# A change to a kernel

A Trainium2 kernel in raw Bass. Each change is traced through the code before it is run; then its result is given, and at the end why.

## The inputs

From the reference program:

~~~python
D_MODEL = 1024
BATCH = 1
SEQ = 256
DEPTH = 2
GRID_W = 64
CTX_LEN = 256
NORM_EPS = 1e-6
ROPE_BASE = 10000.0
DEEPNORM_ALPHA = (2.0 * DEPTH) ** 0.25
DEEPNORM_BETA = (8.0 * DEPTH) ** -0.25
MLA_HEADS = 8
MLA_Q_LORA = 256
MLA_KV_LORA = 128
MLA_NOPE = 64
MLA_ROPE = 32
MLA_V = 64
MLA_SCALE = (MLA_NOPE + MLA_ROPE) ** -0.5
DN_HEADS = 8
DN_HEAD_DIM = 64
DN_WIDTH = DN_HEADS * DN_HEAD_DIM
DN_CONV = 5
DN_CHUNK = 64
GQA_HEADS = 8
GQA_KV_HEADS = 2
GQA_GROUP = GQA_HEADS // GQA_KV_HEADS
GQA_HEAD_DIM = 64
GQA_SCALE = GQA_HEAD_DIM ** -0.5
WINDOW = 128
Q_BLOCK = 128
N_EXPERTS = 64
TOP_K = 8
N_GROUPS = 8
TOPK_GROUPS = 4
EXPERT_DIM = 256
SHARED_DIM = 256
ROUTED_SCALE = 2.5
EXPERT_BLOCK = 128
IN_SIZES = (MLA_Q_LORA, MLA_KV_LORA, MLA_ROPE,
            3 * DN_WIDTH, 2 * DN_HEADS, 2 * DN_HEADS, DN_WIDTH,
            GQA_HEADS * GQA_HEAD_DIM, GQA_KV_HEADS * GQA_HEAD_DIM, GQA_KV_HEADS * GQA_HEAD_DIM,
            3 * D_MODEL)
D_IN = sum(IN_SIZES)
~~~

The reference program's inputs, by name, type and shape:

~~~text
x: float32 [1, 256, 1024]
c: float32 [1, 1024]
ctx: float32 [1, 256, 1024]
c_ctx: float32 [1024]
w_ada: float32 [2, 1024, 6144]
b_ada: float32 [2, 6144]
w_in: float32 [2, 1024, 6336]
mla_q_norm: float32 [2, 256]
mla_kv_norm: float32 [2, 128]
w_uq: float32 [2, 256, 768]
w_ukv: float32 [2, 128, 1024]
dn_conv: float32 [2, 5, 1536]
dn_a_log: float32 [2, 2, 8]
dn_dt_bias: float32 [2, 2, 8]
dn_norm: float32 [2, 64]
gqa_sink: float32 [2, 8]
w_o_mla: float32 [2, 512, 1024]
w_o_dn: float32 [2, 512, 1024]
w_o_gqa: float32 [2, 512, 1024]
w_out: float32 [2, 1024, 1024]
ln1_g: float32 [2, 1024]
ln1_b: float32 [2, 1024]
w_router: float32 [2, 1024, 64]
router_bias: float32 [2, 64]
w_exp_gate: float32 [2, 64, 1024, 256]
w_exp_up: float32 [2, 64, 1024, 256]
w_exp_down: float32 [2, 64, 256, 1024]
w_sh_gate: float32 [2, 1024, 256]
w_sh_up: float32 [2, 1024, 256]
w_sh_down: float32 [2, 256, 1024]
ln2_g: float32 [2, 1024]
ln2_b: float32 [2, 1024]
~~~

## The kernel

This version passes the check below. Parts that the changes do not touch are left out, as marked.

~~~python
from contextlib import ExitStack
import numpy as np
import concourse.bass as bass
from concourse import mybir
F32 = mybir.dt.float32
I32 = mybir.dt.int32
ALU = mybir.AluOpType
ACT = mybir.ActivationFunctionType
AX = mybir.AxisListType
P = 128
D = 1024
KT = D // P
DEPTH = 2
SEG = 256
T = 2 * SEG
NT = T // P
EPS = 1e-6
ALPHA = (2.0 * DEPTH) ** 0.25
GRID_W = 64
Q_LORA, KV_LORA = 256, 128
H = 8
NOPE, ROPE, HD = 64, 32, 64
# ... lines 23 to 28 left out
CH = 64
DW = H * HD
NE, TOPK, NG, TOPG = 64, 8, 8, 4
FE = 256
# ... lines 33 to 46 stand in the diff
MASKED = -1e30
C_DQKV, C_AB, C_GATES = 416, 1952, 3264
ZCH = [(0, 0, 416), (1952, 416, 512), (2464, 928, 512), (2976, 1440, 288)]
ZW = 1728
Z_CQ, Z_CKV, Z_KR, Z_A, Z_B, Z_DZ, Z_GQ, Z_GK, Z_GV = 0, 256, 384, 416, 432, 448, 960, 1472, 1600
LEVELS = 6
# ... lines 53 to 58 stand in the diff
    parts = {}
    parts["ident"] = np.eye(P)
# ... lines 61 to 91 left out
    parts["iota"] = np.tile(i[None, :], (P, 1))
    parts["first32"] = i[:, None] % 32 == 0
    parts["halfid"] = 2 * FAR + i[:, None] // CAP
# ... lines 95 to 111 stand in the diff
        cols += v.shape[1]
    return np.concatenate([np.asarray(v, np.float32) for v in parts.values()], 1), at
# ... lines 114 to 118 left out
    def add(self, ins):
        ins.then_inc(self.sem, 1)
        self.n += 1
    def sync(self):
        self.eng.wait_ge(self.sem, self.n)
    def run(self, ins):
        self.add(ins)
        self.sync()
def trunk(nc, a, out, depth=DEPTH):
    with ExitStack() as ctx:
        def sb(name, shape, dt=F32):
            return ctx.enter_context(nc.sbuf_tensor(name, shape, dt))
# ... lines 131 to 136 left out
        def own_sem(name):
            return ctx.enter_context(nc.semaphore(name))
        X = sb("X", [P, NT, D])
        UT = sb("UT", [P, KT, T])
        CB = sb("CB", [P, NCONST])
        BIG = sb("BIG", [P, 27904 + 3 * 4096])
        AR = BIG[:, 0:27904]
# ... lines 144 to 152 stand in the diff
        PS = ctx.enter_context(nc.psum_tensor("PS", [P, 8, 512], F32))
        mod_d = nc.dram_tensor("mod_d", [DEPTH, 2, 6 * D], F32).ap()
        u_d = nc.dram_tensor("u_d", [T, D], F32).ap()
        y_d = nc.dram_tensor("y_d", [TOPK * T, D], F32).ap()
        blk_d = nc.dram_tensor("blk_d", [2 * P, 1], I32).ap()
        def cst(name):
            o, n = CAT[name]
            return CB[:, o:o + n]
        ident = cst("ident")
# ... lines 162 to 168 left out
        def sm(off, *dims):
            n = int(np.prod(dims))
            v = SM[:, off:off + n]
            if len(dims) == 1:
                return v
            names = "abcde"[:len(dims)]
            return v.rearrange(f"p ({' '.join(names)}) -> p {' '.join(names)}", **{c: k for c, k in zip(names[1:], dims[1:])})
# ... lines 176 to 227 left out
        s_shared = [own_sem(f"s_shared{i}") for i in range(4)]
# ... lines 229 to 231 left out
        SHARED_DOWN = CB[:, P:P + 2 * D].rearrange("p (k n) -> p k n", k=2)
        def load_router_and_down(e, l):
            e.dma_start(SHARED_DOWN, a["w_sh_down"][l].rearrange("(k p) n -> p k n", p=P)).then_inc(s_shared[3], 16)
            e.dma_start(ROUTER, a["w_router"][l].rearrange("(k p) n -> p k n", p=P)).then_inc(s_shared[0], 16)
        def load_shared(e, l):
# ... lines 237 to 242 stand in the diff
        moe = {}
        later = {}
# ... lines 245 to 283 left out
        KEPT_UNITS = (4, 4)
# ... lines 285 to 304 left out
        def stage_start():
# ... lines 306 to 324 left out
            def pe(e):
# ... lines 326 to 351 left out
                m.then_inc(s_rt, 1)
# ... lines 353 to 358 stand in the diff
                    e.tensor_tensor(row[:, i], PS[:, 4 + i % 2, 0:P], row[:, i], ALU.add).then_inc(s_ev, 1)
# ... lines 360 to 379 left out
        OT = [ar(ZW * NT, 4, T), ar(ZW * NT + 2048, 4, T), ar(ZW * NT + 4096, 4, T)]
        O_MLA, O_GQA, _ = OT
# ... lines 382 to 791 left out
        def half(c):
            return slice(64 * c, 64 * c + 64)
# ... lines 794 to 1069 left out
        def stage_dn_scan(l, t0):
# ... lines 1071 to 1082 left out
            R = (ar(4096, 2, 2, 4, CH), ar(5120, 2, 2, 4, CH))
# ... lines 1084 to 1094 left out
            TT = spare(1024, 2, 2, 4, CH)
# ... lines 1096 to 1541 left out
        def root(e, i, s_var, s_std):
            e.wait_ge(s_var, i + 1)
            e.activation(sm(32 + i, 1), sm(17 + 4 * i, 1), ACT.Sqrt).then_inc(s_std, 1)
# ... lines 1545 to 1551 left out
        def stage_merge(l, t0):
# ... lines 1553 to 1586 left out
                            mat, o = (cst("ident"), o_tile(t, c)) if which == 0 else (cst("rev"), o_tile(BACK[t], 1 - c))
# ... lines 1588 to 1659 left out
            def act(e, ch):
# ... lines 1661 to 1664 left out
                for i, t in enumerate(tiles):
# ... lines 1666 to 1671 stand in the diff
                    e.wait_ge(s_ss, i // 2 + 1)
# ... lines 1673 to 1709 left out
            def tail_over(e):
                e.wait_ge(s_tp, 2 * nt)
# ... lines 1712 to 1717 stand in the diff
                def by_head(v):
# ... lines 1719 to 1787 left out
            def pool(e, ch):
                for i in range(KT, 3 * KT):
                    e.wait_ge(s_tm, i + 1)
                    if i >= 2 * KT:
# ... lines 1792 to 1797 stand in the diff
                        e.wait_ge(s_ud[i % 2], 16 * (i // 2))
                    e.tensor_copy(up[:, i % 2, :].rearrange("p (k q) -> p k q", k=KT), u[:, i % 2, :].rearrange("p (q k) -> p k q", k=KT)).then_inc(s_up, 1)
# ... lines 1800 to 1802 left out
        DEST = ar(R0, NT, NE)
# ... lines 1804 to 1806 left out
        XG = ar(M0, 2, D)
        BASE = ar(M0 + 7300, NBASE * 3)
        def stage_route(l, t0):
# ... lines 1810 to 1816 left out
            W, RM, TW = (ar(M0 + 7500 + 256 * i, NT, NE) for i in range(3))
# ... lines 1818 to 1842 left out
            def act(e, ch):
                e.wait_ge(s_lt, 1)
                e.activation(SC[:, t0:NT].rearrange("p (h c) n -> p h c n", h=2), PS[:, 0, 256:256 + nh].rearrange("p (c h n) -> p h c n", h=2, n=NE), ACT.Sigmoid).then_inc(s_sc, 1)
                def gated(i):
                    e.wait_ge(s_gp, i + 1)
                    if i >= 2:
                        e.wait_ge(s_h, i - 1)
# ... lines 1850 to 1861 stand in the diff
                        e.wait_ge(s_bi, 1)
# ... lines 1863 to 1876 stand in the diff
                later["tail_over", l](e)
# ... lines 1878 to 1903 left out
            def pe(e):
# ... lines 1905 to 1921 left out
                def turned_inputs(i):
# ... lines 1923 to 1925 left out
                    for k in range(2):
                        m = e.transpose(PS[:, 2, k * P:(k + 1) * P], HS[:, i % 2, k * P:(k + 1) * P], ident)
# ... lines 1928 to 1938 stand in the diff
                wd = SHARED_DOWN if last else slot(("rsd", l), 0, 2, D)
                if last:
                    e.wait_ge(s_shared[0], 16)
                    e.wait_ge(s_shared[3], 16)
# ... lines 1943 to 1952 left out
                if t0:
# ... lines 1954 to 1959 left out
                    first_rows(e, 0)
# ... lines 1961 to 1966 stand in the diff
                    out(0, 0)
# ... lines 1968 to 1979 left out
                    out(3, 0)
# ... lines 1981 to 1990 stand in the diff
                    for t in tiles:
                        ch.add(e.tensor_tensor_scan(RM[:, t, :], ones, MK[:, t, :], 0.0, ALU.mult, ALU.add))
                    ch.sync()
# ... lines 1994 to 1999 stand in the diff
                    ch.run(e.tensor_tensor(DU[:, R], pos[:, :, 0:FIXED], tb(cst("placefix"), FIXED), ALU.add))
# ... lines 2001 to 2013 left out
                    ch.run(e.scalar_tensor_tensor(out=LEFT, in0=kind(0), scalar=-float(ENTRY), in1=CNT, op0=ALU.mult, op1=ALU.add))
# ... lines 2015 to 2024 stand in the diff
                        ch.run(e.tensor_scalar(GRP2[:, c], CUMG, v12[:, c:c + 1], None, ALU.is_le))
# ... lines 2026 to 2046 left out
                    own = DEST[:, R, 0:FIXED]
                    ch.add(e.tensor_tensor(DU[:, R], DU[:, R], own, ALU.subtract))
                    ch.run(e.tensor_tensor(DF[:, R], pos[:, :, 0:FIXED], tb(cst("rowsfix")[:, 0:FIXED], FIXED), ALU.is_le))
# ... lines 2050 to 2060 stand in the diff
                e.wait_ge(s_b, 16)
# ... lines 2062 to 2095 left out
                ch.run(e.tensor_tensor(CUM[:, R], CUM[:, R], NGT[:, R].rearrange("p (t o) -> p t o", o=1).broadcast_to([P, nt, NE]), ALU.is_le))
# ... lines 2097 to 2104 stand in the diff
                e.wait_ge(s_ps if t0 else s_ct, 1)
# ... lines 2106 to 2123 left out
                    ch.run(e.tensor_scalar(T64[:, 0:TURNS[t0 > 0]], cst("iota")[:, 0:TURNS[t0 > 0]], be, None, ALU.is_lt))
# ... lines 2125 to 2170 left out
            def weights_of_sum(e, ch):
                R = slice(t0, NT)
# ... lines 2173 to 2176 left out
                for k in range(TOPK):
                    ch.run(e.scalar_tensor_tensor(out=TW[:, R], in0=RM[:, R], scalar=float(k + 1), in1=W[:, R], op0=ALU.is_equal, op1=ALU.mult))
# ... lines 2179 to 2184 stand in the diff
        def expert_slots():
            return BIG[:, 27904 - 2 * 6144:27904 + 2 * 6144].rearrange("p (s n) -> p s n", s=SLOTS)
        def stage_experts(l, t0):
            m_ = moe[l] = {k: [sem(f"s_moe_{k}{q}") for q in range(2)] for k in MOE} | moe_dma[l]
# ... lines 2189 to 2194 left out
            XT = free[:, 0:2048].rearrange("p (q k n) -> p q k n", q=2, k=KT)
# ... lines 2196 to 2198 left out
            HT = ar(M0 + 3072, 2, 2 * P)
            OH = ar(M0 + 3584, NT, P)
            ROWS = ar(M0 + 4608, 2, P)
            DC = ar(M0 + 4864, NT)
# ... lines 2203 to 2208 stand in the diff
            slot_of = [j % SLOTS for j in entry_of]
            def parts_of(b):
# ... lines 2211 to 2225 stand in the diff
                return D // parts_of(b)
            def strip(b, g):
                return slice(g * slots_of(b), (g + 1) * slots_of(b))
            def s(name, q):
                return m_[name][q]
            def pairs(e):
                return e.value_load(NPAIR[0:1, 0:1], min_val=1, max_val=TURNS[l])
            def upto(i, b, first=1):
                return i * (nb // 2) + (b // 2 + first)
# ... lines 2235 to 2239 left out
            def scatter(e, b):
                q, h = b % 2, parts_of(b)
                e.indirect_dma_start(out=y_d.rearrange("t (h n) -> (t h) n", h=h), out_offset=bass.IndirectOffsetOnAxis(ap=IXS[:, q:q + 1], axis=0),
# ... lines 2243 to 2251 stand in the diff
            m_["first_gathers"] = first_gathers
            m_["over"] = lambda e: e.wait_ge(s_over, 1)
            def first_rows(e, b):
                e.wait_ge(s("oh", b % 2), upto(0, b))
# ... lines 2256 to 2259 left out
            def pool(e, ch):
# ... lines 2261 to 2263 left out
                with e.Fori(0, pairs(e)) as i:
                    for b in range(nb + 1):
                        if b < nb:
# ... lines 2267 to 2273 stand in the diff
            def transposes(e, b):
                q = b % 2
                for k in range(width_of(b) // P):
                    mm = e.transpose(rows_in(b)[:, k * P:(k + 1) * P], XG[:, q, k * P:(k + 1) * P], ident)
# ... lines 2278 to 2283 stand in the diff
            def hidden(e, b):
                q, sl, per = b % 2, slot_of[b], width_of(b) // P
                step = parts_of(b) // 2
                for k in range(KT):
                    if not step:
                        w = W[:, sl, 0:2 * KT * FE].rearrange("p (g n) -> p g n", g=2)[:, :, k * FE:(k + 1) * FE]
                        mm = e.matmul(PS[:, 2 + q, :].rearrange("p (g n) -> p g n", g=2), XT[:, q, k, :], w, start=k == 0, stop=k == KT - 1)
                        continue
# ... lines 2292 to 2304 stand in the diff
                        for c in range(2):
                            w = 4096 + k * D + c * 512
                            mm = e.matmul(PS[:, 5 + c, :], HT[:, q, k * P:(k + 1) * P], W[:, sl, w:w + 512], start=k == 0, stop=k == 1)
# ... lines 2308 to 2320 stand in the diff
                    m_["first_rows"](e, 2)
                with e.Fori(0, pairs(e)) as i:
                    for b in range(nb):
# ... lines 2324 to 2327 left out
                        e.wait_ge(s("h", q), upto(i, b))
                        hidden(e, b)
                        e.wait_ge(s("xg", 1 - q), upto(i, b + 1) * 16)
# ... lines 2331 to 2348 stand in the diff
                    e.activation(XT[:, q, 0:per], rows_in(b).rearrange("p (k n) -> p k n", k=per), ACT.Copy).then_inc(s("xt", q), 1)
                e.wait_ge(s("tr", 0), 1)
                turned_rows(0)
# ... lines 2352 to 2357 stand in the diff
                        e.wait_ge(s("gu", q), upto(i, b, nb // 2 + 2))
                        e.wait_ge(s("h", q), upto(i, b))
                        _, gated, gate, _ = gating(b)
                        e.activation(gated, gate, ACT.Silu).then_inc(s("sg", q), 1)
                        e.wait_ge(s("tr", 1 - q), upto(i, b + 1))
                        e.wait_ge(s("gu", 1 - q), upto(i, b - 1, nb // 2 + 2))
# ... lines 2364 to 2381 stand in the diff
                e.wait_ge(s_own, own + 2)
                for t in tiles:
                    mm = e.tensor_scalar(OH[:, t, 0:n], cst("iota")[:, 0:n], DC[:, t:t + 1], RC[:, t:t + 1], ALU.is_equal, ALU.mult)
                mm.then_inc(s_own, 1)
                e.wait_ge(s_own, own + 3)
                e.tensor_reduce(ROWS[:, q, 0:n], OH[:, t0:NT, 0:n].rearrange("p t n -> p n t"), AX.X, ALU.add).then_inc(s("oh", q), 1)
            def expert_of(e, entry):
                x = e.value_load(EXPERT[0:1, bass.ds(entry, 1)], min_val=0, max_val=NE - 1)
# ... lines 2390 to 2395 stand in the diff
                    e.tensor_scalar(IXV[:, col:col + 1], PS[:, 7, 0:1], cst("halfid"), None, ALU.add).then_inc(s_own, 1)
                else:
                    e.tensor_scalar(IXV[:, col:col + 1], PS[:, 7, 0:1], 2.0, cst("quarterid"), ALU.mult, ALU.add).then_inc(s_own, 1)
# ... lines 2399 to 2410 stand in the diff
                    one_hot(e, b, dest, cst("blkfix")[:, b:b + 1], slice(j, j + 1), own_of_one_hot[b])
# ... lines 2412 to 2424 left out
            def dve(e, ch):
                def places(i, b):
                    q = b % 2
                    e.wait_ge(s("sc", q), upto(i, b) * 16)
                    e.tensor_copy(IXS[:, q:q + 1], IXV[:, b:b + 1]).then_inc(s_own, 1)
                def results(i, b):
# ... lines 2431 to 2437 stand in the diff
                        own = i * (5 * nb) + (16 + 5 * b - (b > 0))
                        one_hot(e, b + 3, DEST, BASE[:, bass.ds(i * nb + b + 3, 1)], expert_of(e, (i + (b + 3) // nb) * entries + entry_of[(b + 3) % nb]), own)
                        e.wait_ge(s("sg", q), upto(i, b))
# ... lines 2441 to 2459 left out
        def load_expert(sp, l, sl, x, hidden_done=lambda: None, down_done=lambda: None):
# ... lines 2461 to 2502 left out
        def stage_combine(l, t0):
# ... lines 2504 to 2518 left out
            def diagonals(e, i):
                if i >= 3:
                    e.wait_ge(s_sm, (per - 1) * (i - 2))
                for k in range(KV, TOPK):
# ... lines 2523 to 2528 stand in the diff
                for j, nm_ in enumerate(("ln2_g", "ln2_b")):
                    e.dma_start(LNB[:, j, :], a[nm_][l:l + 1, :].broadcast_to([P, D])).then_inc(s_ld, 16)
# ... lines 2531 to 2536 stand in the diff
            def sp(e):
# ... lines 2538 to 2737 left out
~~~

## The check

Each version is built for the chip and then run in the instruction-level simulator with its race detector on. The run must end, and the outputs must be finite and agree with the reference within bounds. A version can fail by a data race, a semaphore race, a deadlock, NaN or inf, wrong values, a read of memory that it has not written, or a refusal by the build. The simulator fills memory that was never written with NaN and refuses most reads of bytes that still belong to an earlier tile.

## Change 1, to the kernel above

~~~diff
--- before.py
+++ after.py
@@ -33,14 +33,12 @@
 ROUTED_SCALE = 2.5
 CAP = 64
 SLOTS = 4
-TURNS = (32, 17)
+TURNS = (32, 16)
 NBASE = TURNS[0] * 2 + 2
 UNIT = 32
-UNITS = ((4, 2, 4, 2), (2, 2, 4, 2, 1, 4, 1, 1))
+UNITS = ((4, 2, 4, 2), (2, 2, 4, 2, 1, 2, 1, 1) * 2)
 ENTRY = 4 * UNIT
 FIXED = 4
-RANK_A = (2, 3, 0, 4, 5, 1, 6, 7)
-RANK_B = (-2, -3, -1, -4, -4, -1, -4, -4)
 FIXED_RANK = 256
 AFTER_A = 1 << 17
 FAR = 1 << 14
@@ -53,6 +51,13 @@
 def blocks_of_turn(l):
     most = 2 if l else 4
     return [(j, u, min(most, n - u)) for j, n in enumerate(UNITS[l]) for u in range(0, n, most)]
+def ranks():
+    order = [j for n in (4, 2, 1) for free in (True, False) for j, u in enumerate(UNITS[1]) if u == n and (j >= FIXED) == free]
+    a, b, given = {}, {}, 0
+    for k, j in enumerate(order):
+        given += j < FIXED
+        a[j], b[j] = k, -given
+    return [a[j] for j in range(len(order))], [b[j] for j in range(len(order))]
 def constants():
     i = np.arange(P)
     same = (i[:, None] // CH) == (i[None, :] // CH)
@@ -95,17 +100,21 @@
     parts["quarterid"] = 4 * FAR + i[:, None] // UNIT
     blocks = blocks_of_turn(1)
     entry = 2 * i[:, None] + np.arange(2)[None, :]
-    parts["lista"] = np.array(RANK_A)[entry % 8]
-    parts["listb"] = np.array(RANK_B)[entry % 8] + entry // 8
+    rank_a, rank_b = ranks()
+    ne = len(UNITS[1])
+    parts["lista"] = np.array(rank_a)[entry % ne]
+    parts["listb"] = np.array(rank_b)[entry % ne] + entry // ne
     parts["listkeep"] = entry >= FIXED
     parts["listfix"] = np.where(entry < FIXED, entry, 0)
-    parts["blka"] = np.tile(np.array([[ENTRY * RANK_A[j] for j, _, _ in blocks]]), (P, 1))
-    parts["blkb"] = np.tile(np.array([[ENTRY * RANK_B[j] + UNIT * u for j, u, _ in blocks]]), (P, 1))
+    parts["blka"] = np.tile(np.array([[ENTRY * rank_a[j] for j, _, _ in blocks]]), (P, 1))
+    parts["blkb"] = np.tile(np.array([[ENTRY * rank_b[j] + UNIT * u for j, u, _ in blocks]]), (P, 1))
     parts["blkfix"] = np.tile(np.array([[ENTRY * (FIXED_RANK + j) + UNIT * u for j, u, _ in blocks if j < FIXED]]), (P, 1))
     parts["placefix"] = np.tile(ENTRY * (FIXED_RANK + np.arange(FIXED)[None, :]) + 1, (P, 1))
     rows = np.array([UNIT * UNITS[1][e] if e < FIXED else 0 for e in range(NE)])
     parts["rowsfix"] = np.tile(rows[None, :] - 1, (P, 1))
     parts["tokid"] = 2 * (i[:, None] + P * np.arange(NT)[None, :])
+    parts["tokrow"] = parts["tokid"] - 2 * FAR
+    parts["latent"] = np.tile(2 * (SEG + np.arange(SEG)[None, :]) - 2 * FAR, (P, 1))
     at, cols = {}, 0
     for n, v in parts.items():
         at[n] = (cols, v.shape[1])
@@ -144,9 +153,9 @@
         RING = BIG[:, 27904:27904 + 3 * 4096].rearrange("p (s n) -> p s n", s=3)
         SM = sb("SM", [P, 1040])
         MT = sb("MT", [P, 2, 2, KT])
-        EXPERT = sb("EXPERT", [1, 2 * P], I32)
+        EXPERT = sb("EXPERT", [1, 2 * P + 4], I32)
         NPAIR = sb("NPAIR", [1, 1], I32)
-        IXG = sb("IXG", [P, 10], I32)
+        IXG = sb("IXG", [P, 18], I32)
         IXV = sb("IXV", [P, 10], I32)
         IXS = sb("IXS", [P, 2], I32)
         BEI = sb("BEI", [P, 2], I32)
@@ -237,6 +246,23 @@
             e.dma_start(SHARED_GATE, a["w_sh_gate"][l].rearrange("(k p) n -> p k n", p=P)).then_inc(s_shared[1], 16)
         def load_shared_up(e, l):
             e.dma_start(SHARED_UP, a["w_sh_up"][l].rearrange("(k p) n -> p k n", p=P)).then_inc(s_shared[2], 16)
+        YS = AR[:, 0:1024].rearrange("p (q n) -> p q n", q=2)
+        SPREAD = AR[:, 1024:1536].rearrange("p (q n) -> p q n", q=2)
+        GAIN2, GAIN4 = AR[:, 1536:2048], AR[:, 2048:2304]
+        SCALED = AR[:, 2304:2304 + P]
+        SLOT = AR[:, 2432:2468].rearrange("p (b n) -> p b n", n=2)
+        TOKEN = AR[:, 2480:2488].rearrange("p (q t n) -> p q t n", q=2, t=2)
+        PLACES = AR[:, 2496:2496 + 320]
+        LAST_LN = UT.rearrange("p k n -> p (k n)")[:, 2048:4096].rearrange("p (i n) -> p i n", i=2)
+        SUM_BANK = ((3, 0), (4, 5))
+        s_gain = own_sem("s_gain")
+        s_spread = [own_sem(f"s_spread{q}") for q in range(2)]
+        s_summed = own_sem("s_summed")
+        s_half_added = own_sem("s_half_added")
+        s_gated_down = own_sem("s_gated_down")
+        s_scaled = own_sem("s_scaled")
+        def into_sum(e, i, c, lhs, rhs, first=False):
+            return e.matmul(PS[:, SUM_BANK[i][c], :], lhs, rhs, start=first, stop=True, skip_group_check=not first)
         phases = []
         MOE = ("oh", "ixp", "ixd", "tr", "xt", "gu", "sg", "h", "ht", "hte", "y", "ye")
         moe_dma = [{k: [own_sem(f"s_moe{l}_{k}{q}") for q in range(2)] for k in ("xg", "sc")} for l in range(depth)]
@@ -353,6 +379,7 @@
                 turned(2)
                 turned(3)
             def dve(e, ch):
+                ch.run(e.memset(EXPERT[:, 2 * P:], 0))
                 e.wait_ge(s_b, 64)
                 for i in range(len(ADA_FIRST)):
                     e.wait_ge(s_ps, i + 1)
@@ -1666,6 +1693,8 @@
                     e.wait_ge(s_sum, i + 1)
                     e.activation(sq[:, t], PS[:, 4 + t, :], ACT.Square).then_inc(s_sq, 1)
                 modulation(e, l, (2,), GM, s_ld, range(t0 // 2, 2))
+                if l == DEPTH - 1:
+                    e.dma_start(GM[:, 0, 0, :], mod_d[l, 1:2, 5 * D:6 * D].broadcast_to([P, D])).then_inc(s_gain, 16)
                 for i, nm_ in enumerate(("ln1_g", "ln1_b")):
                     e.dma_start(LNB[:, i, :], a[nm_][l:l + 1, :].broadcast_to([P, D])).then_inc(s_ld, 16)
                 for i in range(0, nt, 2):
@@ -1712,6 +1741,7 @@
                 e.wait_ge(s_up, nt)
                 e.wait_ge(s_ln, nt)
             later["tail_over", l] = tail_over
+            later["residual_there", l] = lambda e: e.wait_ge(s_ln, nt)
             def dve(e, ch):
                 def over_heads(v):
                     return v.rearrange("p (h o) -> p h o", o=1).broadcast_to([P, H, HD])
@@ -1792,6 +1822,10 @@
                         e.wait_ge(s_mt, i - 2 * KT + 1)
                     mt = i % KT
                     e.tensor_tensor(MT[:, mt, n0:T], MT[:, mt, n0:T], TM[:, i % 2, n0:T], ALU.add).then_inc(s_mt, 1)
+                if l == DEPTH - 1:
+                    e.wait_ge(s_gain, 16)
+                    e.wait_ge(s_shared[3], 16)
+                    e.tensor_tensor(SHARED_DOWN, SHARED_DOWN, GM[:, 0].broadcast_to([P, 2, D]), ALU.mult).then_inc(s_gated_down, 1)
                 for i in range(nt):
                     e.wait_ge(s_u, 2 * i + 2)
                     if i >= 2:
@@ -1850,12 +1884,18 @@
                     e.activation(SGs[:, i % 2], PS[:, 4 + i % 2, 0:FE], ACT.Silu)
                     e.activation(UPs[:, i % 2], PS[:, 4 + i % 2, FE:2 * FE], ACT.Copy).then_inc(s_sg, 1)
                 gated(0)
+                if last:
+                    e.activation(SCALED, ident, ACT.Copy, scale=ALPHA).then_inc(s_scaled, 1)
+                    for parts, gain in ((2, GAIN2), (4, GAIN4)):
+                        rows, n = P // parts, D // parts
+                        for g in range(parts):
+                            e.dma_start(gain[g * rows:(g + 1) * rows], mod_d[l, 1:2, 5 * D + g * n:5 * D + (g + 1) * n].broadcast_to([rows, n])).then_inc(s_gain, 16)
                 for i in range(nt):
                     if i + 1 < nt:
                         gated(i + 1)
                     e.wait_ge(s_hp, i + 1)
                     e.activation(HTs[:, i % 2], PS[:, 2, 0:256].rearrange("p (k q) -> p k q", k=2), ACT.Copy).then_inc(s_he, 1)
-                    for c in range(2):
+                    for c in range(0 if last else 2):
                         e.wait_ge(s_yp, 2 * i + c + 1)
                         e.activation(FS[:, t0 + i, c * 512:(c + 1) * 512], PS[:, 3 - 3 * c, :], ACT.Copy).then_inc(s_ye, 1)
                     if t0 and i == nt - 1:
@@ -1863,14 +1903,14 @@
                         e.dma_start(blk_d.rearrange("(p c) o -> p (c o)", c=2), BEI[:, :]).then_inc(s_be, 16)
             def list_back(e):
                 e.wait_ge(s_be, 16)
-                e.dma_start(EXPERT[:, :], blk_d.rearrange("p o -> o p")).then_inc(s_be, 16)
+                e.dma_start(EXPERT[:, 0:2 * P], blk_d.rearrange("p o -> o p")).then_inc(s_be, 16)
             later["list_back", l] = list_back
             def sp_after(e):
                 if t0 == 0:
                     e.wait_ge(s_bi, 1)
                     e.dma_start(blk_d.rearrange("(p c) o -> p (c o)", c=2), BEI[:, :]).then_inc(s_be, 16)
                     e.wait_ge(s_be, 16)
-                    e.dma_start(EXPERT[:, :], blk_d.rearrange("p o -> o p")).then_inc(s_be, 16)
+                    e.dma_start(EXPERT[:, 0:2 * P], blk_d.rearrange("p o -> o p")).then_inc(s_be, 16)
                     e.wait_ge(s_be, 32)
             later["list_there", l] = lambda e: e.wait_ge(s_be, 32)
             def pool(e, ch):
@@ -1928,11 +1968,22 @@
                     m.then_inc(s_hp, 1)
                 def out(i, c):
                     e.wait_ge(s_he, i + 1)
+                    if last:
+                        e.wait_ge(s_gated_down, 1)
+                        for k in range(2):
+                            into_sum(e, i, c, HTs[:, i % 2, k, :], wd[:, k, c * 512:(c + 1) * 512], first=k == 0)
+                        return
                     if i >= 1:
                         e.wait_ge(s_ye, 2 * i + c - 1)
                     for k in range(2):
                         m = e.matmul(PS[:, 3 - 3 * c, :], HTs[:, i % 2, k, :], wd[:, k, c * 512:(c + 1) * 512], start=k == 0, stop=k == 1)
                     m.then_inc(s_yp, 1)
+                def residual():
+                    later["residual_there", l](e)
+                    e.wait_ge(s_scaled, 1)
+                    for i, t in enumerate(tiles):
+                        for c in range(2):
+                            into_sum(e, i, c, SCALED, X[:, t, c * 512:(c + 1) * 512])
                 first_rows = moe[l]["first_rows"]
                 later["turned", l](e)
                 router = ROUTER if last else slot(("rsd", l), 2 * D, KT, NE)
@@ -1961,6 +2012,7 @@
                     out(1, 0)
                     first_rows(e, 1)
                     out(1, 1)
+                    residual()
                 else:
                     gate_up(e, 1, range(2))
                     turned_inputs(0)
@@ -1981,10 +2033,10 @@
                     first_rows(e, 1)
                     out(3, 1)
                     first_rows(e, 2)
-                e.wait_ge(s_yp, 2 * nt)
                 if not last:
+                    e.wait_ge(s_yp, 2 * nt)
                     e.sem_inc(s_wfree, 2)
-                e.wait_ge(s_ye, 2 * nt)
+                    e.wait_ge(s_ye, 2 * nt)
             def dve(e, ch):
                 R = slice(t0, NT)
                 def row_values():
@@ -1994,6 +2046,10 @@
                     ch.run(e.tensor_tensor(RM[:, R], RM[:, R], MK[:, R], ALU.mult))
                     ch.run(e.tensor_scalar(RV[:, R], RM[:, R], 2.0 * T, -2.0 * (T + FAR), ALU.mult, ALU.add))
                     ch.run(e.tensor_tensor(RV[:, R], RV[:, R], cst("tokid")[:, R].rearrange("p (t o) -> p t o", o=1).broadcast_to([P, nt, NE]), ALU.add))
+                def normalised():
+                    ch.run(e.tensor_reduce(SUM[:, R], W[:, R], AX.X, ALU.add))
+                    ch.run(e.reciprocal(NGT[:, R], SUM[:, R]))
+                    ch.run(e.scalar_tensor_tensor(out=W[:, R], in0=W[:, R], scalar=ROUTED_SCALE, in1=NGT[:, R].rearrange("p (t o) -> p t o", o=1).broadcast_to([P, nt, NE]), op0=ALU.mult, op1=ALU.mult))
                 def sorted_entries():
                     turns, nb = TURNS[l], len(blocks_of_turn(l))
                     pos = PS[:, 6, t0 * NE:NT * NE].rearrange("p (t n) -> p t n", t=nt)
@@ -2015,10 +2071,10 @@
                     ch.run(e.tensor_scalar(kind(1), LEFT, float(UNIT), None, ALU.is_gt))
                     ch.run(e.scalar_tensor_tensor(out=kind(2), in0=LEFT, scalar=0.0, in1=kind(1), op0=ALU.is_gt, op1=ALU.subtract))
                     ch.run(e.tensor_tensor_scan(CUMG, cst("ones")[:, 0:1].broadcast_to([P, 3 * NE]), GRP, 0.0, ALU.mult, ALU.add))
-                    ch.run(e.tensor_scalar(v1, upto(1), 0.2, 0.29, ALU.mult, ALU.add))
+                    ch.run(e.tensor_scalar(v1, upto(1), 0.1, 0.14, ALU.mult, ALU.add))
                     ch.run(e.tensor_scalar(v1, upto(0), 0.5, v1, ALU.mult, ALU.max))
-                    ch.run(e.tensor_scalar(v1, upto(2), 0.125, v1, ALU.mult, ALU.max))
-                    ch.run(e.tensor_scalar(T64[:, 0:turns], cst("iota")[:, 0:turns], 0.5, v1, ALU.subtract, ALU.is_lt))
+                    ch.run(e.tensor_scalar(v1, upto(2), 0.0625, v1, ALU.mult, ALU.max))
+                    ch.run(e.tensor_scalar(T64[:, 0:turns], cst("iota")[:, 0:turns], 0.25, v1, ALU.subtract, ALU.is_lt))
                     ch.run(e.tensor_reduce(n64, T64[:, 0:turns], AX.X, ALU.add))
                     ch.run(e.scalar_tensor_tensor(out=v12, in0=cst("lista"), scalar=n64, in1=cst("listb"), op0=ALU.mult, op1=ALU.add))
                     for c in range(2):
@@ -2050,11 +2106,11 @@
                     ch.run(e.tensor_tensor(DU[:, R], DU[:, R], DF[:, R], ALU.mult))
                     ch.run(e.tensor_tensor(own, own, DU[:, R], ALU.add))
                     ch.run(e.scalar_tensor_tensor(out=OFFS, in0=cst("blka"), scalar=n64, in1=cst("blkb"), op0=ALU.mult, op1=ALU.add))
-                    places = BASE[:, 0:(turns + 1) * nb].rearrange("p (n b) -> p n b", b=nb)
+                    places = PLACES[:, 0:(turns + 1) * nb].rearrange("p (n b) -> p n b", b=nb)
                     ch.run(e.scalar_tensor_tensor(out=places, in0=cst("iota")[:, 0:turns + 1].rearrange("p (n o) -> p n o", o=1).broadcast_to([P, turns + 1, nb]), scalar=float(ENTRY),
                                                   in1=OFFS.rearrange("p (o b) -> p o b", o=1).broadcast_to([P, turns + 1, nb]), op0=ALU.mult, op1=ALU.add))
                     fixed = cst("blkfix")
-                    ch.run(e.tensor_copy(BASE[:, 0:fixed.shape[1]], fixed))
+                    ch.run(e.tensor_copy(PLACES[:, 0:fixed.shape[1]], fixed))
                 later["tail_over", l](e)
                 e.wait_ge(s_lg, 1)
                 e.tensor_copy(LOGITS, PS[:, 0, 0:nh]).then_inc(s_lc, 1)
@@ -2097,8 +2153,13 @@
                 ch.run(e.tensor_tensor(EQ[:, R], EQ[:, R], CUM[:, R], ALU.mult))
                 ch.run(e.tensor_tensor(MK[:, R], MK[:, R], EQ[:, R], ALU.add))
                 e.sem_inc(s_m, 1)
-                row_values()
+                if not last:
+                    row_values()
                 ch.run(e.tensor_tensor(W[:, R], SC[:, R], MK[:, R], ALU.mult))
+                if last:
+                    normalised()
+                    for q in range(2):
+                        ch.run(e.tensor_copy(TOKEN[:, q, :, 0], cst("tokrow")[:, R]))
                 later["rows_stored", l](e)
                 if t0:
                     moe[l]["first_cleared"](e)
@@ -2179,6 +2240,7 @@
                     ch.run(e.tensor_reduce(WK[:, k, R], TW[:, R], AX.X, ALU.add))
                 e.sem_inc(s_wk, 1)
             later["weights_of_sum", l] = weights_of_sum
+            later["weights", l] = lambda x: W[:, t0:NT, x]
             later["placed", l] = lambda e: e.wait_ge(s_placed, 1)
             later["weights_there", l] = lambda e: e.wait_ge(s_wk, 1)
             return dict(act=act, pe=pe, dve=dve, pool=pool, sp_after=sp_after)
@@ -2203,6 +2265,7 @@
             RC = ar(M0 + 4868, NT)
             LAST = ar(M0 + 4872, 1)
             W = expert_slots()
+            folded = l == DEPTH - 1
             blocks = blocks_of_turn(l)
             nb, entries = len(blocks), len(UNITS[l])
             entry_of = [j for j, _, _ in blocks]
@@ -2211,15 +2274,23 @@
                 return 4 // blocks[b % nb][2]
             def rows_in(b):
                 w = width_of(b)
+                if folded:
+                    return PS[:, 2, 0:w]
                 return PS[:, 0:2, :].rearrange("p b n -> p (b n)") if w == D else PS[:, b % 2, 0:w]
             def rows_out(b):
                 w = width_of(b)
+                if folded:
+                    return PS[:, 6, 0:w]
                 return PS[:, 5:7, :].rearrange("p b n -> p (b n)") if w == D else PS[:, 5 + b % 2, 0:w]
+            def hidden_out(b, n):
+                return PS[:, 1, b % 2 * FE:b % 2 * FE + n] if folded else PS[:, 2 + b % 2, 0:n]
+            def turned_hidden(n):
+                return PS[:, 7, P:P + n] if folded else PS[:, 4, 0:n]
             def gating(b):
                 q, hid = b % 2, 2 * FE // max(2, parts_of(b))
                 if parts_of(b) == 1:
                     return HB[:, q], SGL[:, q], PS[:, 2 + q, 0:FE], PS[:, 2 + q, FE:2 * FE]
-                return HB[half(1), q, 0:hid], SGL[half(1), q, 0:hid], PS[half(0), 2 + q, 0:hid], PS[half(1), 2 + q, 0:hid]
+                return HB[half(1), q, 0:hid], SGL[half(1), q, 0:hid], hidden_out(b, hid)[half(0)], hidden_out(b, hid)[half(1)]
             def slots_of(b):
                 return P // parts_of(b)
             def width_of(b):
@@ -2243,9 +2314,10 @@
                                      in_=YB[:, q, 0:width_of(b)], in_offset=None,
                                      bounds_check=h * TOPK * T - 1, oob_is_err=False).then_inc(s("sc", q), 16)
             def first_gathers(e):
-                e.wait_ge(s_own, 4)
-                for q in range(2):
-                    scatter(e, q)
+                if not folded:
+                    e.wait_ge(s_own, 4)
+                    for q in range(2):
+                        scatter(e, q)
                 for b in range(2):
                     e.wait_ge(s("ixd", b % 2), upto(0, b))
                     gather(e, b)
@@ -2267,7 +2339,7 @@
                             e.wait_ge(s("ixd", 1 - b % 2), upto(i, b + 3))
                             e.sem_inc(s_tick, 1)
                             gather(e, b + 3)
-                        if b:
+                        if b and not folded:
                             e.wait_ge(s("ye", 1 - b % 2), upto(i, b - 1, 2))
                             e.sem_inc(s_tick, 1)
                             scatter(e, b - 1)
@@ -2278,6 +2350,11 @@
                 mm.then_inc(s("tr", q), 1)
             def rows_of_slots(e, b):
                 q = b % 2
+                if folded:
+                    for t in range(2):
+                        mm = e.matmul(PS[:, 7, 0:2], OH[:, 2 * q + t, :], TOKEN[:, q, t, :], start=t == 0, stop=t == 1)
+                    mm.then_inc(s("ixp", q), 1)
+                    return
                 for g in range(parts_of(b)):
                     mm = e.matmul(PS[strip(b, g), 7, 0:1], ROWS[:, q, 0:slots_of(b)], cst("ones")[:, 0:1], start=True, stop=True)
                 mm.then_inc(s("ixp", q), 1)
@@ -2292,13 +2369,13 @@
                     xt = XT[:, q, k % per, strip(b, k // per)]
                     for g in range(parts_of(b)):
                         w = W[:, sl, g // step * 2048 + k * FE:g // step * 2048 + (k + 1) * FE]
-                        mm = e.matmul(PS[strip(b, g), 2 + q, 0:FE // step], xt, w[:, g % step::step], start=k == 0, stop=k == KT - 1)
+                        mm = e.matmul(hidden_out(b, FE // step)[strip(b, g)], xt, w[:, g % step::step], start=k == 0, stop=k == KT - 1)
                 mm.then_inc(s("gu", q), 1)
             def down(e, i, b):
                 q, sl, n, cols = b % 2, slot_of[b], slots_of(b), width_of(b)
-                e.wait_ge(s("hte", q), upto(i, b))
+                e.wait_ge(s("hte", q), upto(i, b, 2 if folded else 1))
                 e.wait_ge(s("ye", q), upto(i, b))
-                if D in (cols, width_of(b - 1)):
+                if folded or D in (cols, width_of(b - 1)):
                     e.wait_ge(s("ye", 1 - q), upto(i, b - 1, 2))
                 for k in range(2):
                     if n == P:
@@ -2308,13 +2385,44 @@
                         continue
                     for g in range(parts_of(b)):
                         w = 4096 + k * D + g * cols
-                        mm = e.matmul(PS[strip(b, g), 5 + q, 0:cols], HT[:, q, k * n:(k + 1) * n], W[:, sl, w:w + cols], start=k == 0, stop=k == 1)
+                        mm = e.matmul(rows_out(b)[strip(b, g)], HT[:, q, k * n:(k + 1) * n], W[:, sl, w:w + cols], start=k == 0, stop=k == 1)
                 mm.then_inc(s("y", q), 1)
+            quarters = [b for b in range(nb) if parts_of(b) == 4]
+            def added(e, b, t, g):
+                q, cols = b % 2, width_of(b)
+                c, at = divmod(g * cols, 512)
+                return e.matmul(PS[:, SUM_BANK[t][c], at:at + cols], SPREAD[strip(b, g), q, t * P:(t + 1) * P], YS[strip(b, g), q, 0:cols],
+                                start=False, stop=True, skip_group_check=True)
+            def fold(e, i, b, over=False):
+                q = b % 2
+                e.wait_ge(s("ye", q), upto(i, b, 2))
+                e.wait_ge(s_spread[q], upto(i, b, 2))
+                if parts_of(b) == 4:
+                    for t, g in ((0, 0), (0, 2), (1, 1), (1, 3)):
+                        mm = added(e, b, t, g)
+                    mm.then_inc(s_half_added, 1)
+                    return
+                for t in range(2):
+                    for g in range(2):
+                        mm = added(e, b, t, g)
+                    if over:
+                        mm.then_inc(s_summed, 1)
+            def fold_rest(e, i, b, over=False):
+                if parts_of(b) != 4:
+                    return
+                e.wait_ge(s_half_added, i * len(quarters) + (1 + len([k for k in quarters if k <= b])))
+                for t in range(2):
+                    for g in (1 - t, 3 - t):
+                        mm = added(e, b, t, g)
+                    if over:
+                        mm.then_inc(s_summed, 1)
             def pe(e):
                 for q in range(2):
                     e.sem_inc(s("gu", q), nb // 2 + 1)
                     e.sem_inc(s("ht", q), 1)
                     e.sem_inc(s("y", q), nb // 2)
+                    if folded:
+                        e.sem_inc(s("hte", q), 1)
                 e.wait_ge(s("xg", 0), 16)
                 transposes(e, 0)
                 if t0:
@@ -2331,18 +2439,34 @@
                         transposes(e, b + 1)
                         e.wait_ge(s("oh", 1 - q), upto(i, b + 3))
                         e.wait_ge(s("ixd", q), upto(i, b + 2))
+                        if folded:
+                            e.wait_ge(s("hte", 1 - q), upto(i, b - 1, 2))
                         rows_of_slots(e, b + 3)
+                        if b and folded:
+                            fold(e, i, b - 2)
                         if b:
                             down(e, i, b - 1)
+                        if b and folded:
+                            fold_rest(e, i, b - 2)
                         e.wait_ge(s("h", q), upto(i, b, 2))
+                        if folded:
+                            e.wait_ge(s("ixd", 1 - q), upto(i, b + 3))
                         e.sem_inc(s_tick, 1)
                         for k in range(min(2, blocks[b][2])):
                             if parts_of(b) == 1:
-                                mm = e.transpose(PS[:, 4, k * P:(k + 1) * P], HB[:, q, k * P:(k + 1) * P], ident)
+                                mm = e.transpose(turned_hidden(2 * P)[:, k * P:(k + 1) * P], HB[:, q, k * P:(k + 1) * P], ident)
                             else:
-                                mm = e.transpose(PS[:, 4, k * CAP:(k + 1) * CAP], HB[half(1), q, k * P:(k + 1) * P], ident[half(1), half(1)])
+                                mm = e.transpose(turned_hidden(2 * CAP)[:, k * CAP:(k + 1) * CAP], HB[half(1), q, k * P:(k + 1) * P], ident[half(1), half(1)])
                         mm.then_inc(s("ht", q), 1)
+                    if folded:
+                        fold(e, i, nb - 2)
                     down(e, i, nb - 1)
+                    if folded:
+                        fold_rest(e, i, nb - 2)
+                if folded:
+                    n = pairs(e)
+                    fold(e, n, -1, True)
+                    fold_rest(e, n, -1, True)
             def act(e, ch):
                 def turned_rows(b):
                     q, per = b % 2, width_of(b) // P
@@ -2352,6 +2476,8 @@
                 if t0:
                     later["list_back", l](e)
                 later["placed", l](e)
+                if folded:
+                    m_["ahead"](e)
                 with e.Fori(0, pairs(e)) as i:
                     for b in range(nb):
                         q = b % 2
@@ -2364,18 +2490,33 @@
                         turned_rows(b + 1)
                         e.wait_ge(s("ht", q), upto(i, b, 2))
                         e.wait_ge(s("y", q), upto(i, b, nb // 2))
-                        e.activation(HT[:, q, 0:2 * slots_of(b)], PS[:, 4, 0:2 * slots_of(b)], ACT.Copy).then_inc(s("hte", q), 1)
-                m_["ahead"](e)
+                        e.activation(HT[:, q, 0:2 * slots_of(b)], turned_hidden(2 * slots_of(b)), ACT.Copy).then_inc(s("hte", q), 1)
+                if not folded:
+                    m_["ahead"](e)
                 n = pairs(e)
                 for q in range(2):
                     e.wait_ge(s("xg", q), upto(n, 2 - q) * 16)
                     ch.run(e.activation(LAST, ident[:, 0:1], ACT.Copy))
+                    if folded:
+                        continue
                     e.wait_ge(s("sc", q), upto(n, 0) * 16)
                     ch.run(e.activation(LAST, ident[:, 0:1], ACT.Copy))
-                e.sem_inc(s_over, 1)
-                m_["diagonals"](e)
+                if not folded:
+                    e.sem_inc(s_over, 1)
+                    m_["diagonals"](e)
             def one_hot(e, b, dest, base, x, own):
                 q, n = b % 2, slots_of(b)
+                if folded:
+                    dc = DC[:, 2 * q:2 * q + 2]
+                    e.tensor_tensor(dc.rearrange("p (t o) -> p t o", o=1), dest[:, t0:NT, x],
+                                    base.rearrange("p (t o) -> p t o", o=1).broadcast_to([P, len(tiles), 1]), ALU.subtract).then_inc(s_own, 1)
+                    e.tensor_copy(TOKEN[:, q, :, 1:2], later["weights", l](x)).then_inc(s_own, 1)
+                    e.wait_ge(s_own, own + 2)
+                    slots = cst("iota")[:, 0:n].rearrange("p (o n) -> p o n", o=1).broadcast_to([P, parts_of(b), n])
+                    for j in range(2):
+                        mm = e.tensor_scalar(OH[:, 2 * q + j, :].rearrange("p (g n) -> p g n", n=n), slots, dc[:, j:j + 1], None, ALU.is_equal)
+                    mm.then_inc(s("oh", q), 1)
+                    return
                 e.tensor_tensor(DC[:, t0:NT].rearrange("p (t o) -> p t o", o=1), dest[:, t0:NT, x],
                                 base.rearrange("p (t o) -> p t o", o=1).broadcast_to([P, len(tiles), 1]), ALU.subtract).then_inc(s_own, 1)
                 e.tensor_copy(RC[:, t0:NT].rearrange("p (t o) -> p t o", o=1), RV[:, t0:NT, x]).then_inc(s_own, 1)
@@ -2390,6 +2531,13 @@
                 return bass.ds(x, 1)
             def indices(e, b, own):
                 q, col, h = b % 2, b % nb, parts_of(b)
+                if folded:
+                    if h == 2:
+                        e.tensor_scalar(IXG[:, col:col + 1], PS[:, 7, 0:1], cst("halfid"), None, ALU.add)
+                    else:
+                        e.tensor_scalar(IXG[:, col:col + 1], PS[:, 7, 0:1], 2.0, cst("quarterid"), ALU.mult, ALU.add)
+                    e.tensor_copy(SLOT[:, col], PS[:, 7, 0:2]).then_inc(s("ixd", q), 1)
+                    return
                 if h == 1:
                     e.tensor_scalar(IXV[:, col:col + 1], PS[:, 7, 0:1], 0.5, float(FAR), ALU.mult, ALU.add).then_inc(s_own, 1)
                 elif h == 2:
@@ -2399,12 +2547,20 @@
                 e.wait_ge(s_own, own + 1)
                 e.tensor_scalar(IXG[:, col:col + 1], IXV[:, col:col + 1], h * FAR | (h * T - 1), None, ALU.bitwise_and).then_inc(s("ixd", q), 1)
             def first_cleared(e):
+                if folded:
+                    for q in range(2):
+                        e.sem_inc(s("h", q), 1)
+                    e.sem_inc(s("ye", 0), 1)
+                    e.sem_inc(s_spread[0], 1)
+                    e.memset(YS[:, 1], 0.0).then_inc(s("ye", 1), 1)
+                    e.memset(SPREAD[:, 1], 0.0).then_inc(s_spread[1], 1)
+                    return
                 for q in range(2):
                     for x in ("h", "ye"):
                         e.sem_inc(s(x, q), 1)
                     e.memset(IXS[:, q:q + 1], 4 * FAR).then_inc(s_own, 2)
             m_["first_cleared"] = first_cleared
-            own_of_one_hot, own_of_index = (4, 7, 11), (10, 14, 15)
+            own_of_one_hot, own_of_index = ((0, 2, 4), (0, 0, 0)) if folded else ((4, 7, 11), (10, 14, 15))
             def first_one_hot(e, b, dest):
                 j = entry_of[b]
                 if t0:
@@ -2431,7 +2587,31 @@
                     q = b % 2
                     e.wait_ge(s("y", q), upto(i, b, nb // 2 + 1))
                     e.tensor_copy(YB[:, q, 0:width_of(b)], rows_out(b)).then_inc(s("ye", q), 1)
+                def folded_results(i, b):
+                    q, w = b % 2, width_of(b)
+                    e.wait_ge(s("y", q), upto(i, b, nb // 2 + 1))
+                    e.tensor_tensor(YS[:, q, 0:w], rows_out(b), GAIN2 if parts_of(b) == 2 else GAIN4, ALU.mult).then_inc(s("ye", q), 1)
+                    e.wait_ge(s("ixd", q), upto(i, b))
+                    e.tensor_scalar(SPREAD[:, q], cst("latent"), SLOT[:, b, 0:1], SLOT[:, b, 1:2], ALU.is_equal, ALU.mult).then_inc(s_spread[q], 1)
                 later["list_there", l](e)
+                if folded:
+                    e.wait_ge(s_gain, 7 * 16)
+                    with e.Fori(0, pairs(e)) as i:
+                        for b in range(nb):
+                            q = b % 2
+                            one_hot(e, b + 3, DEST, PLACES[:, bass.ds(i * nb + b + 3, 1)], expert_of(e, (i + (b + 3) // nb) * entries + entry_of[(b + 3) % nb]), i * (2 * nb) + (6 + 2 * b))
+                            e.wait_ge(s("sg", q), upto(i, b))
+                            e.wait_ge(s("ht", q), upto(i, b))
+                            n = min(2, blocks[b][2])
+                            pairs_of = lambda v: v.rearrange("p (c k) -> p k c", k=n)
+                            made, gated, _, up = gating(b)
+                            e.tensor_tensor(made.rearrange("p (k c) -> p k c", k=n), pairs_of(gated), pairs_of(up), ALU.mult).then_inc(s("h", q), 1)
+                            e.wait_ge(s("ixp", 1 - q), upto(i, b + 3))
+                            indices(e, b + 3, 0)
+                            if b:
+                                folded_results(i, b - 1)
+                        folded_results(i, nb - 1)
+                    return
                 with e.Fori(0, pairs(e)) as i:
                     for b in range(nb):
                         q = b % 2
@@ -2523,6 +2703,10 @@
                     m = e.activation(DG[i % 3][:, k - KV], ident, ACT.Copy, scale=WK[:, k, tiles[i]:tiles[i] + 1])
                 m.then_inc(s_dg, 1)
             def ahead(e):
+                if not more:
+                    for j, nm_ in enumerate(("ln2_g", "ln2_b")):
+                        e.dma_start(LAST_LN[:, j, :], a[nm_][l:l + 1, :].broadcast_to([P, D])).then_inc(s_ld, 16)
+                    return
                 modulation(e, l, (5,), GM, s_ld, range(t0 // 2, 2))
             def first_diagonals(e):
                 later["weights_there", l](e)
@@ -2531,6 +2715,35 @@
                 for i in range(2):
                     diagonals(e, i)
             moe[l]["ahead"], moe[l]["diagonals"] = ahead, first_diagonals
+            def last_act(e, ch):
+                for i, t in enumerate(tiles):
+                    root(e, i, s_var, s_std)
+                for i, t in enumerate(tiles):
+                    for c in range(2):
+                        e.wait_ge(s_x, 2 * i + c + 1)
+                        e.dma_start(out[0, (t - 2) * P:(t - 1) * P, c * 512:(c + 1) * 512], X[:, t, c * 512:(c + 1) * 512]).then_inc(s_out, 16)
+                e.wait_ge(s_out, 32 * nt)
+            def last_dve(e, ch):
+                e.wait_ge(s_ld, 32)
+                for i, t in enumerate(tiles):
+                    st, mv = sm(64 + 12 * i, 2, 6), sm(16 + 4 * i, 2)
+                    e.wait_ge(s_summed, i + 1)
+                    for c in range(2):
+                        ch.add(e.bn_stats(st[:, c, :], PS[:, SUM_BANK[i][c], :]))
+                    ch.sync()
+                    ch.run(e.bn_aggr(mv, st.rearrange("p a b -> p (a b)")))
+                    e.tensor_scalar(mv[:, 1:2], mv[:, 1:2], EPS, None, ALU.add).then_inc(s_var, 1)
+                for i, t in enumerate(tiles):
+                    mv, rs = sm(16 + 4 * i, 2), sm(48 + i, 1)
+                    e.wait_ge(s_std, i + 1)
+                    ch.add(e.reciprocal(rs, sm(32 + i, 1)))
+                    for c in range(2):
+                        o = slice(c * 512, (c + 1) * 512)
+                        ch.run(e.scalar_tensor_tensor(out=X[:, t, o], in0=PS[:, SUM_BANK[i][c], :], scalar=mv[:, 0:1], in1=LAST_LN[:, 0, o], op0=ALU.subtract, op1=ALU.mult))
+                        e.scalar_tensor_tensor(out=X[:, t, o], in0=X[:, t, o], scalar=rs, in1=LAST_LN[:, 1, o], op0=ALU.mult, op1=ALU.add).then_inc(s_x, 1)
+            if not more:
+                moe[l]["ahead"], moe[l]["diagonals"] = ahead, None
+                return dict(act=last_act, dve=last_dve)
             def loaded(e, i, j):
                 n = i * per + j
                 e.wait_ge(s_yr[n % NB], 16 * (n // NB + 1))
~~~

### Trace

1. The hunks, in order.
- `TURNS`, `UNITS`: layer 1 gets 16 entries, (2,2,4,2,1,2,1,1) twice; `RANK_A/B` go.
- `ranks()` and constants: `tokrow` (4 columns), `latent` (256 columns), wider `blka`, `blkb`.
- `EXPERT` 260 wide, `IXG` 18 wide.
- New views `YS`, `SPREAD`, `GAIN2/4`, `SCALED`, `SLOT`, `TOKEN`, `PLACES` in `AR[0:2816]`; `LAST_LN` in `UT`; `SUM_BANK`; six semaphores.
- Start: memset of the `EXPERT` tail.
- Merge: gate row into `GM[:, 0, 0]` (`s_gain`); GpSimd scales `SHARED_DOWN` (`s_gated_down`).
- Route: `SCALED`, six gain DMAs; shared down and `residual()` into banks 3, 0, 4, 5; waits on `s_yp`, `s_ye` dropped; new turn count; `TOKEN`.
- Experts, folded: banks 2, 6, 1, 7; scatters dropped; `fold`, `fold_rest`; new `one_hot`, `indices`, vector loop.
- Combine: `last_act`, `last_dve`.

2. Shapes. `blocks_of_turn(1)` gives 2+2+4+2+1+2+1+1 split by 2, so 1,1,2,1,1,1,1,1 = 9 blocks, then 9 more if the second half repeats: `UNITS[1]` is the printed tuple times 2, so `nb` = 18. `IXG` has 18 columns, `SLOT` 36/2 = 18, and `PLACES` needs 17·18 = 306 of 320. The last `expert_of` index is (15+1)·16+2 = 258, inside 260 and zeroed by the memset. `parts_of` is 2,2,2,2,2,4,2,4,4 per half, never 1. These all fit.

3. Turn count. Sixteen entries hold two 4-unit, eight 2-unit and six 1-unit places, which the factors 0.5, 0.1 and 0.0625 match. `v1` up to 64·0.0625 = 4 is far below 16. In `ranks()` the order is 11→no: entries with 4 units are j = 2 and 10, so free 10 comes first (rank 0, b = 0) and fixed 2 second (rank 1, b = −1). On the old tuple the function gives j=5 rank 0, j=2 rank 1, whereas the old table had j=2 rank 0, b = −1. With entry = 2+8k, the old index is k−1 for rank 0; the new index for j=2 is n+k−1 for k ≥ 1, following j=10's 0..n−1. The list stays contiguous.

4. `s_gain`. One DMA in merge gives 16, then 2+4 DMAs give 96, total 112 = `7 * 16`. Can the route DMAs meet GpSimd's `wait_ge(s_gain, 16)` early? They follow `gated(0)`, which waits `s_gp`; the matmuls behind it read `UT`, and merge's GpSimd stream passes its wait before its `s_up` copies. Whether `s_gp` stands behind `s_up` depends on lines left out (`later["turned"]`, stage barriers). `e.wait_ge(s_gated_down, 1)` orders only `out`, which comes later. This remains a possible semaphore race.

5. Sum banks against route users. Bank 0 holds logits in `PS[:, 0, 0:nh]` and `256:256+nh`; `out(0, 1)` wrote bank 0 before the change as well, so that edge is unchanged. Tile 1 now goes to banks 4 and 5. `gated(i)` reads `PS[:, 4 + i % 2]`. `out(1, 0)` waits `s_he >= 2`, incremented by the activation issued after `gated(1)` on ScalarE, whose queue the Trainium skill's PSUM page calls strict FIFO; `s_hp` also follows the GpSimd step on `s_sg`. Both gate reads are over before bank 4 is overwritten.

6. Written bits. `first=k == 0` starts each bank once over 512 columns and 128 partitions. Everything later has `start=False`. No other start lands in 3, 0, 4, 5 in the printed code: rows use 2, hidden 1, down 6, indices 7. The sum accumulates as meant.

7. Bank 1 is shared by both parities: `hidden_out` gives columns 0:256 for q=0 and 256:512 for q=1. Does `hidden(b+1)` write while block b is read? The readers are the Silu (`s("sg")`) and the vector product (`s("h", q)`). In trip b, PE waits `s("h", q), upto(i, b, 2)` before the transposes: with the pre-increment of 1, b=0 needs 2, the product of block 0. `hidden(1)` follows in the next trip. Silu precedes the product through `s("sg")`. The edge closes; Silu and the product themselves are ordered too.

8. Bank 2 single-buffered. `transposes(b+1)` overwrites rows of block b, which `turned_rows(b)` reads. `hidden(b)` needs `XT[:, q]`, so a wait on `xt` must stand in lines 2324 to 2327, which are left out. Route's `turned_inputs` also uses bank 2, read by the `s_he` copy, and `out(1, 0)` waits `s_he >= 2` on the same PE stream.

9. Bank 7. Columns 0:2 hold indices, 128:256 the turned hidden. `rows_of_slots(b+3)` waits `hte[1-q]` at `upto(i, b-1, 2)`: b=0 gives −1+2 = 1 (pre-increment), b=1 gives 2 on `hte[0]`, the copy of block 0. The transposes wait `ixd[1-q]` at `upto(i, b+3)`, so the vector reads are done. ScalarE's copy of block b against the vector's `indices(b+4)`: the latter waits `ixp`, behind the `hte` wait. In `indices` only the second read carries `ixd`; both are on the in-order vector queue. The pre-increment `e.sem_inc(s("hte", q), 1)` is issued by PE, before its transposes that ScalarE's increments depend on.

10. Bank 6 and `YS`. `down(b)` waits `ye[1-q]` at `upto(i, b-1, 2)`, the read of block b−1; b=0 needs 1, the memset. `folded_results(b)` rewrites `YS[q]` and `SPREAD[q]` after `y[q]` from `down(b)`, which PE issues after `fold(b-2)`... checked: in trip b+1 PE runs `fold(b-1)`, `down(b)`, `fold_rest(b-1)`; `fold_rest(b-2)` ran a trip earlier. Matmuls complete in order, so parity q is free. First trip: b=1 folds block −1, parity 1, zeros from the memsets, `parts_of` 4, columns 0:256. It waits `ye[1] >= 1`, `s_spread[1] >= 1`. Met.

11. `s_half_added`. `quarters` = 5,7,8,14,16,17. Turn 0: block −1 waits 1; block 5 waits 2; block 16 waits 6. Turn 1, block −1 waits 6+1 = 7, the seventh increment. The final fold waits 6n+1. Counts agree.

12. Row tiles. The Trainium skill's PSUM page warns that writes from different row tiles into one bank collide. A quarter fold writes banks 3 (g0), 0 (g2), 4 (g1), 5 (g3), then, after the wait, 3 (g1), 0 (g3), 4 (g0), 5 (g2). A half fold writes 3 and 4 from rows 0:64, 0 and 5 from rows 64:128. Across blocks: `fold_rest(7)` writes bank 3 from rows 32:64, and `fold(8)` from rows 0:32. Between them PE waits `ht`? It waits `h`, `ixd`, then `hte[1-q]` for block b's copy, which waited `ht`, incremented by transposes issued after `fold_rest`. Closed within a turn. At the turn's end: trip 17 folds 15, transposes, then `fold(16)` waits `ye[0]` for block 16, which follows `down(16)`, issued after `fold(15)`. Closed. `fold_rest(16)` is followed by `fold(-1)` of the next turn behind `ye[1]` of block 17; `down(17)` was issued before `fold_rest(16)`. In trip 1 of the next turn the `hte[0]` wait closes it. After the last turn nothing does: `fold(e, n, -1, True)` waits only `ye[1]` and `s_spread[1]`, both descending from `down(17)`. `fold_rest(16)` writes bank 3 from rows 32:64, and `fold(17)` writes bank 3 from rows 0:32 with no wait on the former's completion. Banks 0, 4, 5 likewise.

13. Remaining places. `SLOT[:, b]` is rewritten 18 blocks later, and read behind `ixd`. `s_summed` gets 2 from the final `fold_rest`; `last_dve` reads banks 3, 0 while PE writes 4, 5. The owners of `AR[0:2816]` and of `UT[2048:4096]` in route are left out.

14. Weighing. Counts, shapes and accumulation hold. The one gap shown by printed lines is the unordered pair of row tiles in step 12, present on every run at the final fold. Step 4 is only possible. The forecast is a PSUM bank conflict reported as a data race.

Verdict before the run: it fails with a data race (chance of passing: 42 in 100).

### Result

The version failed with a data race.

~~~text
PsumBankConflict: PSUM bank conflict (core 0): PE WRITE(PS) and the earlier PE WRITE(PS) both use PSUM bank 3, partitions 0-31, and nothing orders them: the earlier instruction is PE instruction #12248 and engine PE is only synchronized with PE instructions through #12247. PSUM collision: two Tensor Engine matmuls from different row tiles (stationary operands at SBUF partitions 32 and 0, tiling mode 32x128) write the same PSUM bank quadrant (partitions 0-127 and 0-127) without ordering. The PE array runs different row tiles of one tiling mode concurrently; on trn2 this is NRT error 1004 (PSUM_COLLISION) at 4 or more fp32 columns per matmul and silently wrong sums at 1-2 columns.
Prior Instruction I-17978 :  PE Matmult wait:S[s_half_added]>=R[PE_tmp_17975] out=[dt.float32@PS_set+1792:[[4096, 128], [1, 256]]] in=[dt.float32@BIG_set+1286144:[[40192, 32], [1, 256]], dt.float32@BIG_set+1287168:[[40192, 32], [1, 128]]] start_tensor_calc=False stop_tensor_calc=True tile_size=(32, 128) tile_position=(32, 0) 
Current Instruction I-17999 :  PE Matmult wait:S[s_spread1]>=R[PE_tmp_17995] out=[dt.float32@PS_set+1536:[[4096, 128], [1, 256]]] in=[dt.float32@BIG_set+512:[[40192, 32], [1, 256]], dt.float32@BIG_set+1280:[[40192, 32], [1, 128]]] start_tensor_calc=False stop_tensor_calc=True tile_size=(32, 128) tile_position=(0, 0) 
~~~

## Trying a fix

Step 12 found this. The earlier write, `s_half_added`, SBUF partition 32, bank 3 columns 256:512, is `fold_rest` of block 16; the current one, `s_spread1`, partition 0, is `fold(e, n, -1, True)`. The repair needs a completion increment on that `fold_rest`, waited before the final fold.

~~~diff
--- before.py
+++ after.py
@@ -2398,4 +2398,6 @@
                 e.wait_ge(s("ye", q), upto(i, b, 2))
                 e.wait_ge(s_spread[q], upto(i, b, 2))
+                if over:
+                    e.wait_ge(s_half_added, i * (len(quarters) + 1))
                 if parts_of(b) == 4:
                     for t, g in ((0, 0), (0, 2), (1, 1), (1, 3)):
@@ -2411,5 +2413,5 @@
                 if parts_of(b) != 4:
                     return
-                e.wait_ge(s_half_added, i * len(quarters) + (1 + len([k for k in quarters if k <= b])))
+                e.wait_ge(s_half_added, i * (len(quarters) + 1) + (1 + len([k for k in quarters if k <= b])))
                 for t in range(2):
                     for g in (1 - t, 3 - t):
@@ -2417,4 +2419,6 @@
                     if over:
                         mm.then_inc(s_summed, 1)
+                if b == nb - 2:
+                    mm.then_inc(s_half_added, 1)
             def pe(e):
                 for q in range(2):
~~~

Each turn now adds seven to `s_half_added`: six half folds and the completion of `fold_rest(16)`. Block 5 waits 7i+2, block 16 waits 7i+6, and the final fold waits 7n before its own increment, then 7n+1, so the count neither blocks nor passes early. Matmuls complete in order, so the last one's increment covers all four. The remaining risk is a fault in the last layer norm or wrong values, which the stop at the final fold hid. Chance of passing: 77 in 100.

The patched version passed the check.

The pass confirms the step 12 pair and the count of seven per turn; no chip ran it. The patch cures the fault: the final fold can start only after `fold_rest(16)` has completed, which gives up that one overlap. Issuing the turn's last `fold_rest` before `down(e, i, nb - 1)` would also order the pair, through `s("ye", q)`, at the price of holding `down` back in every turn. So the increment on that `fold_rest`, which the try said the repair needs, is one way and not the only one.

## Why change 1 failed

The rule comes from the Trainium skill's PSUM page: matmuls from different row tiles must not write one bank × quadrant at once, and software must order them. Before the change these folds did not exist: results left through `YB` and `scatter`. On a chip an overlap at 256 columns raises error 1004 by that page; whether these two overlap in time was not run.

The trace in hindsight. Step 12 decided it, naming the pair, bank 3 and both row tiles.

Step 1 says "six semaphores"; there are seven, as `s_spread` holds two. Step 3 says "`v1` up to 64·0.0625 = 4", but `v1` is the maximum of three terms, and the same 64 gives 6.4 + 0.14 = 6.54 in the first; the counts behind it are in left-out lines. Step 11 says "The final fold waits 6n+1", which is true of the closing `fold_rest` alone: `fold` had no wait on `s_half_added`, and that was the gap.

Steps 4, 8 and 13 also rested on left-out lines. The patched version keeps the `s_gain` lines of step 4 unchanged and passes, so the simulator finds no semaphore race there; the same holds for bank 2 and the `AR` and `UT` views. None of this is settled for the chip.

To carry over. When matmuls from different row tiles of one tiling mode write one PSUM bank × quadrant across a software-pipelined loop, check for each neighbouring pair that an explicit drain stands between them, or a wait that reaches the completion of the earlier matmul, or of a matmul issued after it, since matmuls complete in order. Check the code after the loop separately, since the waits that order the pair inside the loop may not stand there.
